# A change to a kernel

A Trainium2 kernel in raw Bass. Each change is traced through the code before it is run; then its result is given, and at the end why.

## The inputs

From the reference program:

~~~python
D_MODEL = 1024
BATCH = 1
SEQ = 128
DEPTH = 2
DEC_BATCH = 1
DEC_SEQ = 256
PAST_LEN = 128
GRID_W = 64
N_MIX = (DEPTH + 1) // 2
N_CONV = DEPTH // 2
MLA_HEADS = 8
MLA_NOPE = 64
MLA_ROPE = 32
MLA_V = 64
Q_LORA = 384
KV_LORA = 256
ROPE_BASE = 10000.0
Q_BLOCK = 128
RET_HEADS = 8
RET_DK = 64
RET_DV = 64
RET_CHUNK = 128
EVEN_SPLITS = (Q_LORA, KV_LORA, MLA_ROPE, RET_HEADS * RET_DK, RET_HEADS * RET_DK,
               RET_HEADS * RET_DV, RET_HEADS * RET_DV)
IN_EVEN = sum(EVEN_SPLITS)
MIX_WIDTH = MLA_HEADS * MLA_V + RET_HEADS * RET_DV
CONV_W = 3
D_FF = 2816
N_EXPERTS = 8
TOP_K = 2
D_FF_EXPERT = 2816
ALPHA = (2.0 * DEPTH) ** 0.25
BETA = (8.0 * DEPTH) ** -0.25
kernel_name = 'hybrid_mla_retention_shortconv_diffusion_step'
~~~

The reference program's inputs, by name, type and shape:

~~~text
x_prompt: float32 [1, 128, 1024]
x_sample: float32 [1, 256, 1024]
c: float32 [1, 1024]
cache_ckv: float32 [1, 1, 128, 256]
cache_kpe: float32 [1, 1, 128, 32]
state_ret_fwd: float32 [1, 1, 8, 64, 64]
state_ret_bwd: float32 [1, 1, 8, 64, 64]
c_ctx: float32 [1024]
w_mod: float32 [2, 1024, 6144]
b_mod: float32 [2, 6144]
ln_g: float32 [2, 2, 1024]
ln_b: float32 [2, 2, 1024]
w_in_mix: float32 [1, 1024, 2720]
q_a_gain: float32 [1, 384]
kv_a_gain: float32 [1, 256]
w_q_b: float32 [1, 384, 768]
w_kv_b: float32 [1, 256, 1024]
ret_decay_fwd: float32 [1, 8]
ret_decay_bwd: float32 [1, 8]
w_out_mix: float32 [1, 1024, 1024]
w_in_conv: float32 [1, 1024, 3072]
conv_w: float32 [1, 3, 1024]
w_out_conv: float32 [1, 1024, 1024]
ffn_gate: float32 [1, 1024, 2816]
ffn_up: float32 [1, 1024, 2816]
ffn_down: float32 [1, 2816, 1024]
router_w: float32 [1, 1024, 8]
router_b: float32 [1, 8]
exp_gate: float32 [1, 8, 1024, 2816]
exp_up: float32 [1, 8, 1024, 2816]
exp_down: float32 [1, 8, 2816, 1024]
~~~

## The kernel

This version passes the check below. Parts that the changes do not touch are left out, as marked.

~~~python
from contextlib import ExitStack
import numpy as np
import concourse.bass as bass
from concourse import mybir
from concourse.bass import ds
F32 = mybir.dt.float32
F32R = mybir.dt.float32r
I32 = mybir.dt.int32
ALU = mybir.AluOpType
ACT = mybir.ActivationFunctionType
AX = mybir.AxisListType.X
P = 128
D = 1024
KD = D // P
TILES = 3
T_ALL = TILES * P
PAST = 128
Q_LORA, KV_LORA, ROPE, NOPE, HEADS, DV = 384, 256, 32, 64, 8, 64
HD = HEADS * DV
KQ, KKV = Q_LORA // P, KV_LORA // P
IN_EVEN = Q_LORA + KV_LORA + ROPE + 4 * HD
FF = 2816
# ... lines 23 to 28 left out
C_Q, C_KV, C_PE = 0, Q_LORA, Q_LORA + KV_LORA
C_RQ = C_PE + ROPE
C_RK, C_RV, C_RG = C_RQ + HD, C_RQ + 2 * HD, C_RQ + 3 * HD
PROJ_CHUNKS = [(0, C_RQ // 2), (C_RQ // 2, C_RQ // 2), (C_RQ, 512), (C_RK, 512), (C_RV, 512), (C_RG, 512)]
RET_CHUNKS = range(2, 6)
UNIT = 2048
RAW = 3
SPLIT = 3
AHEAD = 2
PAIR = 256
PAIRS = FF // PAIR
PHASE_PAIRS = [range(0, 6), range(6, PAIRS)]
PHASE_DOWN = [[2] * len(p) for p in PHASE_PAIRS]
WIDE = 2 * PAIR
CHUNK_PAIRS = [(0, 1), (2, 3), (4, 5), (6, 7), (8, 9), (10,)]
PHASE_CHUNKS = [range(0, 3), range(3, 6)]
CHUNKS = len(CHUNK_PAIRS)
FFN_UNITS = 3 * PAIRS
GATHER_AT = FFN_UNITS - 5
MOD_CHUNKS = [(layer, v, h) for layer in (0, 1) for v in range(6) for h in (0, 1)]
MOD_FIRST = [0, 1, 2, 3]
MOD_IN_PROJ = [6, 7]
MOD_AFTER_PROJ = [8, 9]
# ... lines 52 to 62 stand in the diff
GATE_PLACE = [MOD_ORDER.index(g) for g in (4, 10, 16, 22)]
def _stream():
    out, at = [], {}
    def add(name, n, key=None):
        at[name if key is None else (name, key)] = len(out)
        out.extend((name, key, i) for i in range(n))
    def mods(chunks):
        for g in chunks:
            add("mod", 2, g)
# ... lines 72 to 78 left out
    mods(MOD_AFTER_MLA)
    for c in RET_CHUNKS:
        for h in (0, 1):
# ... lines 82 to 88 stand in the diff
        add("ffn", 1, u)
    mods([MOD_LN1])
    for n in range(12):
# ... lines 92 to 97 left out
STREAM, AT = _stream()
U_MOE = len(STREAM)
U_KV, U_QA, U_QB, U_OUT0, U_OUT1 = (AT[x] for x in ("kv", "qa", "qb", "out0", "out1"))
assert FFN_UNITS % RAW == 0 and FFN_UNITS % SPLIT == 0
def dense_unit(u):
    return AT["ffn", u]
# ... lines 104 to 138 left out
    at, cols = 0, {}
    for k, v in parts.items():
        cols[k] = (at, at + v.shape[1])
# ... lines 142 to 146 left out
def weight_unit(w, n, expert=None):
    def halves(mat, c0, width, k0, nk):
        half = (nk + 1) // 2
        src = mat.rearrange("(k p) n -> p k n", p=P)
        return [(b - a, src[:, k0 + a:k0 + b, c0:c0 + width]) for a, b in ((0, half), (half, nk))]
    def rows(mat, k0):
        src = mat.rearrange("(k p) n -> p k n", p=P)
        return [(1, src[:, k0 + a:k0 + a + 1, :]) for a in (0, 1)]
    def ffn(gate, up, down, i):
        for phase in (0, 1):
            pairs, downs = PHASE_PAIRS[phase], PHASE_DOWN[phase]
            if i < 2 * len(pairs):
                chunk = CHUNK_PAIRS[PHASE_CHUNKS[phase][i // 4]]
                c, k0 = chunk[0] * PAIR, 4 * (i % 2)
                if len(chunk) == 2:
                    return halves((gate, up)[i % 4 // 2], c, WIDE, k0, 4)
                return [(4, m.rearrange("(k p) n -> p k n", p=P)[:, k0:k0 + 4, c:c + PAIR]) for m in (gate, up)]
            i -= 2 * len(pairs)
            if i < len(downs):
                return rows(down, 2 * pairs[0] + 2 * i)
            i -= len(downs)
# ... lines 168 to 171 left out
        layer, v, half = MOD_CHUNKS[key]
# ... lines 173 to 188 left out
    name, key, _ = STREAM[n] if n < U_MOE else ("moe", None, 0)
    first, words = {"qa": (2 * HD, KQ * HD), "qb": (2 * HEADS * ROPE, KQ * HEADS * ROPE)}.get(name, (UNIT // 2, UNIT))
    if name == "proj":
        first, words = (c * PROJ_CHUNKS[key[0]][1] for c in (2, 4))
    return slice(0, first), slice(first, words)
def build(nc, t, outs):
    ctx = ExitStack()
    with ctx:
        sems = {}
        def sem(name):
            if name not in sems:
                sems[name] = ctx.enter_context(nc.semaphore(name))
            return sems[name]
        KB = 1024
# ... lines 203 to 205 left out
        ctx.enter_context(nc.sbuf_tensor("arena", [P, (arena_bytes - 64) // 4], F32))
        at = [base + 64]
# ... lines 208 to 220 left out
        R_X = region(12 * KB)
        X = place("X", [P, TILES, D], F32, R_X)
        R_H, R_G, R_P, R_Y = region(24 * KB), region(24 * KB), region(36 * KB), region(12 * KB)
# ... lines 224 to 244 left out
        hT = [place(f"hT_{x}", [P, KD, T_ALL], F32R, R_H, o * KB) for x, o in (("hi", 0), ("lo", 12))]
        tile_bytes, ret_cols = 4 * IN_EVEN, 4 * C_RQ
        ckvT = [place(f"ckvT_{x}", [P, KKV, 4 * P], F32R, R_P, ret_cols + o * KB) for x, o in (("hi", 0), ("lo", 4))]
        qnT = [place(f"qnT_{x}", [P, KQ, T_ALL], F32R, R_P, ret_cols + o * tile_bytes) for x, o in (("hi", 1), ("lo", 2))]
# ... lines 249 to 257 left out
        ln_rows = place("ln_rows", [P, 2, D], F32, R_G, 0)
# ... lines 259 to 283 left out
        m4_mid = [place(f"m4_mid_{x}", [P, 512], F32R, R_P, o * tile_bytes) for x, o in (("hi", 2), ("lo", 1))]
        gate_bias_mid = place("gate_bias_mid", [P, D], F32, R_P, 32640)
        prodT = [place(f"prodT_{x}", [P, 12, T_ALL], F32R, R_P, o * KB) for x, o in (("hi", 0), ("lo", 18))]
        byT = [place(f"byT_{x}", [P, KD, T_ALL], F32R, R_P, o * KB) for x, o in (("hi", 0), ("lo", 12))]
# ... lines 288 to 294 left out
        mixT = [place(f"mixT_{x}", [P, KD, T_ALL], F32R, R_H, o * KB) for x, o in (("hi", 0), ("lo", 12))]
# ... lines 296 to 323 left out
        ps = ctx.enter_context(nc.psum_tensor("ps", [P, 8, 512], F32))
        block = ctx.enter_context(nc.Block())
        def val(k, per, e):
            return k if e is None else e * per + k
        def act_split(act, n, e=None):
            s = n % SPLIT
            if n >= SPLIT:
                act.wait_ge(sem("w_used"), val(n - SPLIT + 1, FFN_UNITS, e))
            for part, cols in enumerate(unit_parts(n)):
                act.wait_ge(sem(f"raw_landed{n % RAW}_{part}"), val(16 * (n // RAW + 1), 16 * FFN_UNITS // RAW, e))
                nc.scalar.copy(w_hi[:, s, cols], raw[:, n % RAW, cols]).then_inc(sem("w_hi_ready"), 1)
        def dve_split(dve, n, e=None):
            s = n % SPLIT
            for part, cols in enumerate(unit_parts(n)):
                dve.wait_ge(sem("w_hi_ready"), val(2 * n + part + 1, 2 * FFN_UNITS, e))
                nc.vector.tensor_tensor(w_lo[:, s, cols], raw[:, n % RAW, cols], w_hi[:, s, cols].bitcast(F32),
# ... lines 340 to 347 stand in the diff
        class Routed:
            def __init__(self, eng, kind, name):
                self.eng, self.kind, self.name = eng, kind, name
                self.counts = [eng.alloc_register(f"{name}_count{e}") for e in range(N_EXP)]
                self.behind = [eng.alloc_register(f"{name}_{what}") for what in ("tiles", "scatters")]
# ... lines 353 to 359 left out
            def add(self, tiles):
                self.eng.reg_add(self.behind[0], self.behind[0], tiles)
                self.eng.reg_add(self.behind[1], self.behind[1], (1, 4, 6)[tiles - 1])
            def by_tiles(self, e, expert):
                eng, name = self.eng, self.name
                count, (tiles0, scat0) = self.counts[e], self.so_far()
                eng.br_lt(count, P + 1, on_true=f"{name}_one{e}", on_false=f"{name}_more{e}")
                with nc.body(f"{name}_one{e}", valid_engines=[self.kind]):
                    past = eng.mark_branch_hint_location()
                    expert(1, e, tiles0, scat0)
# ... lines 370 to 381 stand in the diff
        def split_in_loop(eng, one, u, e):
            if u + AHEAD < FFN_UNITS:
                if u:
                    one(eng, U_MOE + u + AHEAD, e)
            elif e < N_EXP - 1:
                one(eng, U_MOE + u + AHEAD, e)
        class Weights:
            def __init__(self, pe, n, e=None):
                pe.wait_ge(sem("w_ready"), val(2 * n + 2, 2 * FFN_UNITS, e))
                self.hi, self.lo = w_hi[:, n % SPLIT, :], w_lo[:, n % SPLIT, :]
            def used(self, ins):
                ins.then_inc(sem("w_used"), 1)
        def product3(out, a, b, start, stop):
            nc.tensor.matmul(out, a[0], b[0], start=start, stop=False)
            nc.tensor.matmul(out, a[0], b[1], start=False, stop=False)
            return nc.tensor.matmul(out, a[1], b[0], start=False, stop=stop)
# ... lines 398 to 401 left out
        def mod_sums(g):
            if g in MOD_MID:
                return proj[:, 2, 0:HD]
            return m4_last[MOD_LAST.index(g)][:, :] if g in MOD_LAST else m4[:, :]
        def gate_parts(g):
            return [x[:, :] for x in (m4_mid if g in MOD_MID else m4_parts)]
        ckv_dst, kpe_dst = outs[2], outs[3]
        @block.sync
        def _(sp):
            def load(n, e=None):
                for (nk, src), (part, cols) in zip(weight_unit(t, n, e), enumerate(unit_parts(n))):
# ... lines 413 to 415 left out
                    dst = raw[:, n % RAW, cols].rearrange("p (k n) -> p k n", k=nk)
# ... lines 417 to 445 left out
        def _(pool):
            step = [0]
            def chain(ins):
                step[0] += 1
                ins.then_inc(sem("pool_step"), 1)
                pool.wait_ge(sem("pool_step"), step[0])
            def get(dst, src, name):
                pool.dma_start(dst, src).then_inc(sem(name), 16)
            pool.wait_ge(sem("w_used"), 3)
            get(X[:, 0, :], t["x_prompt"][0], "x_in")
            get(X[:, 1:3, :], t["x_sample"][0].rearrange("(t p) d -> p t d", p=P), "x_in")
            pool.wait_ge(sem("w_used"), 2 * len(MOD_FIRST))
# ... lines 458 to 495 left out
            for k in range(4):
# ... lines 497 to 502 left out
                    pool.wait_ge(sem("x_full"), TILES * k)
# ... lines 504 to 507 left out
                if k < 2:
                    nl, nv = ((0, 5), (1, 2))[k]
                    pool.wait_ge(sem("post_done"), MOD_POSTS[GATE_PLACE[k] + 2])
                    get(gate_bias[:, :], t["b_mod"][nl][nv * D:(nv + 1) * D].unsqueeze(0).broadcast_to([P, D]), "gbias_in")
                for i in range(TILES):
                    if k == 3 and i == 2:
                        pool.wait_ge(sem("x_ready"), TILES * k + 1)
                        pool.wait_ge(sem("ln_rows_in"), 32 * (k + 1))
                        chain(pool.tensor_tensor(X[:, 0, :], X[:, 0, :], last_rows[:, 0, :], ALU.mult))
                        pool.tensor_tensor(X[:, 0, :], X[:, 0, :], last_rows[:, 1, :], ALU.add).then_inc(sem("y_ready0"), 1)
                    pool.wait_ge(sem("ln_var"), TILES * k + i + 1)
                    pool.tensor_tensor(mv[:, i, 3:4], mv[:, i, 2:3], cst("mhalf")[:, 0:1], ALU.pow).then_inc(sem("ln_pow"), 1)
# ... lines 520 to 543 stand in the diff
                        mm(ps[:, 6, :], st_cond[:, kc, :], w.hi[:, cols], start=kc == 0, stop=False)
                        last = mm(ps[:, 6, :], st_cond[:, kc, :], w.lo[:, cols], start=False, stop=kc == KD - 1)
                    w.used(last)
            def mod_post(g, conds=(0, 1)):
                place_ = MOD_ORDER.index(g)
                pe.wait_ge(sem("m4_ready"), place_ + 1)
                posts = MOD_POSTS[place_]
                if posts >= 1:
                    pe.wait_ge(sem("post_done"), posts)
                if g in GATES:
                    pe.wait_ge(sem("selrow_ready"), 1)
                    pe.wait_ge(sem("m4_lo"), GATES.index(g) + 1)
                    hi, lo = gate_parts(g)
# ... lines 557 to 563 left out
                            pe.wait_ge(sem("post_done"), posts + 1)
# ... lines 565 to 571 left out
            def modulations(chunks, flush=False):
                for g in chunks:
                    if pending:
                        mod_post(pending.pop())
                    mod_products(g)
                    pending.append(g)
                if flush and pending:
                    mod_post(pending.pop())
            def turn_x(k, tiles=range(TILES)):
                for i in tiles:
                    if k:
                        pe.wait_ge(sem("x_ready"), TILES * (k - 1) + i + 1)
                    for half in (0, 1):
                        for j in range(4):
                            kc = 4 * half + j
                            last = nc.tensor.transpose(ps[:, 2 * i + half, j * P:(j + 1) * P],
                                                       X[:, i, kc * P:(kc + 1) * P], ident)
                        last.then_inc(sem("xT_ready"), 1)
            def input_ready(k, i, half):
                pe.wait_ge(sem("hT_ready"), 2 * TILES * k + 2 * i + half + 1)
# ... lines 592 to 602 left out
            def begin(g):
                mod_products(g)
                pending.append(g)
# ... lines 606 to 632 left out
            pe.wait_ge(sem("post_done"), MOD_POSTS[MOD_ORDER.index(MOD_AFTER_MLA[0])])
# ... lines 634 to 731 left out
            def values(m):
                i, h = items[m]
                pe.wait_ge(sem("eT_ready"), m + 1)
                if h == 0:
                    if i == 0:
                        pe.wait_ge(sem("m4_ready"), MOD_ORDER.index(MOD_AFTER_MLA[0]) + 1)
                    elif i == 1:
                        pe.wait_ge(sem("post_done"), MOD_POSTS[MOD_ORDER.index(MOD_AFTER_MLA[0]) + 1])
                    else:
                        pe.wait_ge(sem("att_done"), 1)
                tiles = [0] if i == 0 else [1, 2, 3]
                for j, kt in enumerate(tiles):
                    v = V01[:, kt, :] if kt < 2 else V23[:, kt - 2, :]
                    last = mm(ps[:, 6 + i % 2, h * DV:(h + 1) * DV], ET[:, m % 2, j * P:(j + 1) * P],
                              v[:, h * DV:(h + 1) * DV], start=j == 0, stop=j == len(tiles) - 1)
                last.then_inc(sem("o_ready"), 1)
# ... lines 748 to 864 left out
            def turn_mix(chunks):
                for k in chunks:
                    if k >= 2:
                        pe.wait_ge(sem("mixT_ready"), k - 1)
                    for i in range(TILES):
# ... lines 870 to 896 stand in the diff
                if k == 4:
                    pe.wait_ge(sem("mix_ready"), TILES)
                    turn_mix(range(4, KD))
                if k >= 4:
                    pe.wait_ge(sem("mixT_ready"), k + 1)
# ... lines 902 to 912 stand in the diff
                single = tiles == 1
                acc = (lambda i, half: 2 + half) if single else all_banks
                def turn_prod(c):
# ... lines 916 to 923 stand in the diff
                        b = (7 if i == 2 else 6) if tiles == 3 else 6 + c % 2
                        o = (i % 2) * PAIR
# ... lines 926 to 929 left out
                for phase in (0, 1):
                    pairs = PHASE_PAIRS[phase]
                    waiting = []
                    for c in PHASE_CHUNKS[phase]:
# ... lines 934 to 952 stand in the diff
                            after_unit(u)
                            u += 1
                        waiting = list(CHUNK_PAIRS[c])
                    if not single:
                        pe.wait_ge(sem("prod_ready"), val(chunks0 + c + 1, per_chunk, e))
                    def ready(k):
# ... lines 959 to 986 stand in the diff
                for third in range(3):
                    w = Weights(pe, AT["conv", (f, third)])
                    for j in (0, 1):
                        if f:
                            pe.wait_ge(sem(("conv_c_in", "z_ready", "by_ready")[third]), 2 * (f - 1) + j + 1)
                        for k in range(KD):
                            cols = slice(k * 256 + j * P, k * 256 + (j + 1) * P)
# ... lines 994 to 1001 left out
                    if 3 * f + third in MOD_IN_CONV:
                        begin(MOD_IN_CONV[3 * f + third])
            def ready_conv(k):
                if k == 0:
# ... lines 1006 to 1016 stand in the diff
                    turn_x(3, (2,))
                for k in range(KD):
# ... lines 1019 to 1038 left out
            def gather(g, bank):
                pe.wait_ge(sem("sel_ready"), g + 1)
                for half in (0, 1):
                    cols = slice(half * 512, half * 512 + 512)
# ... lines 1043 to 1076 left out
            pe.wait_ge(sem("post_done"), MOD_POSTS[-1])
            def expert(tiles, e, tiles0, scat0):
# ... lines 1079 to 1097 left out
                def between(u):
# ... lines 1099 to 1109 left out
                            pe.wait_ge(sem("pT_lo"), val(PAIRS + PAIRS, PAIRS, e))
# ... lines 1111 to 1133 left out
        def _(act):
            split = splitter(lambda n: act_split(act, n))
            step = [0]
            def chain(ins):
# ... lines 1138 to 1150 stand in the diff
                    done = 2 * TILES * norm + n
                    cols = slice(i * P, (i + 1) * P)
                    act.wait_ge(sem("xT_ready"), done + 1)
                    if dst is None:
                        if n >= 2:
                            act.wait_ge(sem("hT_ready"), done - 1)
# ... lines 1157 to 1176 left out
            act.wait_ge(sem("post_done"), MOD_POSTS[len(MOD_FIRST)])
# ... lines 1178 to 1185 left out
                act.wait_ge(sem("w_used"), n + 1)
# ... lines 1187 to 1219 left out
                    act.wait_ge(sem("w_used"), done + 1)
# ... lines 1221 to 1243 left out
                    act.wait_ge(sem("w_used"), AT["proj", (RET_CHUNKS[chunk], half)] + 1)
# ... lines 1245 to 1296 left out
            for i in range(TILES):
                act.wait_ge(sem("ret_out"), i + 1)
                nc.scalar.copy(mix[1][:, i, :], ps[:, 3 + i, :]).then_inc(sem("ret_in"), 1)
            def mix_hi(chunks):
                for k in chunks:
                    act.wait_ge(sem("mix_turned"), k + 1)
                    nc.scalar.copy(mixT[0][:, k, :], ps[:, 6 + k % 2, 0:T_ALL]).then_inc(sem("mixT_hi"), 1)
            mix_hi(range(4))
            split(U_OUT0)
            split(U_OUT0 + 1)
            act.wait_ge(sem("small_out"), 16 * 4)
# ... lines 1308 to 1314 stand in the diff
                pairs0, chunks0 = (0, 0) if e is None else (PAIRS, CHUNKS)
                per, per_chunk = (None, None) if e is None else (PAIRS, CHUNKS)
                prod = hidden(e)
# ... lines 1318 to 1327 left out
                for phase in (0, 1):
                    waiting = []
                    for c in PHASE_CHUNKS[phase]:
                        wide = len(CHUNK_PAIRS[c]) == 2
# ... lines 1332 to 1337 left out
                                act.wait_ge(sem("w_used"), val(unit(u - 1) + 1, FFN_UNITS, e))
# ... lines 1339 to 1342 left out
                        waiting = list(CHUNK_PAIRS[c])
# ... lines 1344 to 1349 left out
            def dense_phase(phase, u):
                if phase == 0:
                    act.wait_ge(sem("w_used"), dense_unit(u - 1) + 1)
                    for i in (1, 2):
# ... lines 1354 to 1366 stand in the diff
                    split(unit)
                    for j in (0, 1):
# ... lines 1369 to 1371 left out
                        else:
                            act.wait_ge(sem("w_used"), unit + 1)
                        if third == 0:
                            if f:
                                act.wait_ge(sem("z_ready"), 2 * (f - 1) + j + 1)
                            nc.scalar.copy(conv_c[:, j, :], ps[:, m % 6, 0:T_ALL]).then_inc(sem("conv_c_in"), 1)
# ... lines 1378 to 1433 left out
                    act.wait_ge(sem("w_used"), val(expert_unit(u), FFN_UNITS, e))
# ... lines 1435 to 1446 left out
        def _(dve):
# ... lines 1448 to 1451 left out
            def chain(ins):
                step[0] += 1
                ins.then_inc(sem("dve_step"), 1)
                dve.wait_ge(sem("dve_step"), step[0])
            def mod_out(g, conds=(0, 1)):
                layer, v, half = MOD_CHUNKS[g]
                posts = MOD_POSTS[MOD_ORDER.index(g)]
                if v % 3 == 2:
                    if g in GATES:
                        hi, lo = gate_parts(g)
                        dve.wait_ge(sem("m4_ready"), MOD_ORDER.index(g) + 1)
# ... lines 1463 to 1465 left out
                    for cond in conds:
                        dve.wait_ge(sem("post_ready"), posts + cond + 1)
                        cols = slice(half * 512, half * 512 + 512)
                        bias = gate_bias_mid if g in MOD_MID else gate_bias_last if g in MOD_LAST else gate_bias
                        bank = 7 - cond if g in GATES else 7
                        tt(gate_bc[:, cond, cols], ps[:, bank, :], bias[:, cols], ALU.add).then_inc(sem("post_done"), 1)
                else:
# ... lines 1473 to 1475 left out
                    src = ps[:, 7, 0:8].rearrange("p (k c) -> p k c", c=2)
                    slot = 4 * layer + 2 * (v // 3) + v % 3
                    stt(mod_col[:, slot, 4 * half:4 * half + 4, :], src, float(v % 3), b, ALU.add, ALU.add).then_inc(sem("post_done"), 1)
            pending = []
            def modulations(chunks, flush=False):
                for g in chunks:
                    split(AT["mod", g])
                    if pending:
                        mod_out(pending.pop())
                    split(AT["mod", g] + 1)
                    pending.append(g)
                if flush and pending:
                    mod_out(pending.pop())
            def fold(k, posts):
                shift, scale = mod_col[:, 2 * (k + 1), :, :], mod_col[:, 2 * (k + 1) + 1, :, :]
                g, b = (cols1[:, 48 + 32 * v + 8 * k:56 + 32 * v + 8 * k].unsqueeze(2).broadcast_to([P, KD, 2]) for v in (0, 1))
                dve.wait_ge(sem("post_done"), posts)
                tmp = small[:, 16:32].rearrange("p (k c) -> p k c", c=2)
                chain(tt(tmp, scale, b, ALU.mult))
                chain(tt(shift, shift, tmp, ALU.add))
                tt(scale, scale, g, ALU.mult).then_inc(sem("folded"), 1)
            def full_rows(k, i):
                rows = ln_rows if k < 2 else ln_rows_late
# ... lines 1499 to 1505 stand in the diff
                    n = 2 * i + half
                    part = (slice(None), slice(4 * half, 4 * half + 4), slice(i * P, (i + 1) * P))
                    dve.wait_ge(sem("hT_hi"), 2 * TILES * norm + n + 1)
                    tt(hT[1][part], hf[:, n % 2, :, :], hT[0][part].bitcast(F32), ALU.subtract).then_inc(sem("hT_ready"), 1)
            def layer_norm(k, summed, ready):
                halves = lambda ap: ap.rearrange("p (a n) -> p a n", a=2)
                def weigh(i):
                    ready(i)
                    s, y, g = summed(i), halves(Y[:, i, :]), halves(gate_bc[:, min(i, 1), :])
                    chain(tt(y, s, g, ALU.mult))
                def moments(i):
                    if k:
                        dve.wait_ge(sem("x_full"), TILES * (k - 1) + i + 1)
                    else:
                        dve.wait_ge(sem("x_in"), 64)
                    alpha = 1.0 if k == 1 else ALPHA
                    chain(stt(X[:, i, :], X[:, i, :], alpha, Y[:, i, :], ALU.mult, ALU.add))
                    nc.vector.bn_stats(stats[:, i, 0, :], X[:, i, 0:512])
                    chain(nc.vector.bn_stats(stats[:, i, 1, :], X[:, i, 512:D]))
                    chain(nc.vector.bn_aggr(mv[:, i, 0:2], stats[:, i, :, :].rearrange("p a n -> p (a n)")))
                    ts(mv[:, i, 2:3], mv[:, i, 1:2], LN_EPS, None, ALU.add).then_inc(sem("ln_var"), 1)
                def normalise(i):
                    if k == 3 and i:
                        dve.wait_ge(sem("ln_rows_in"), 32 * (k + 1))
                        chain(stt(X[:, i, :], X[:, i, :], mv[:, i, 0:1], last_rows[:, 0, :], ALU.subtract, ALU.mult))
                        dve.wait_ge(sem("ln_pow"), TILES * k + i + 1)
                        stt(X[:, i, :], X[:, i, :], mv[:, i, 3:4], last_rows[:, 1, :], ALU.mult, ALU.add).then_inc(sem(f"y_ready{i}"), 1)
                        return
# ... lines 1534 to 1545 stand in the diff
                        dve.wait_ge(sem("acc_out"), (TILES - 1) * k + i + 1)
                    else:
                        dve.wait_ge(sem("w_used"), last_unit + 1)
# ... lines 1549 to 1551 left out
            for g, (src, o) in enumerate(((cond_hi, 0), (cond_lo, 0), (cond_hi, 8), (cond_lo, 8))):
                nc.vector.tensor_copy(st_cond[:, :, 32 * g:32 * g + 32],
                                      src[:, o:o + 8].bitcast(F32).unsqueeze(2).broadcast_to([P, KD, 32])).then_inc(sem("cond_ready"), 1)
# ... lines 1555 to 1674 left out
            def split_mod(g):
                split(AT["mod", g])
                split(AT["mod", g] + 1)
# ... lines 1678 to 1735 left out
            for m in range(6):
                if m % 2 == 0 and m >= 2:
                    dve.wait_ge(sem("ret_out"), m // 2)
                masked(m)
                if m == 1:
# ... lines 1741 to 1747 stand in the diff
                    tt(mixT[1][:, k, :], ps[:, 6 + k % 2, 0:T_ALL], mixT[0][:, k, :].bitcast(F32), ALU.subtract).then_inc(sem("mixT_ready"), 1)
            mix_lo(range(4))
            split(U_OUT0)
            for i in range(TILES):
                head_norm(i)
# ... lines 1753 to 1760 stand in the diff
                pairs0, chunks0 = (0, 0) if e is None else (PAIRS, CHUNKS)
                per, per_chunk = (None, None) if e is None else (PAIRS, CHUNKS)
                prod = hidden(e)
# ... lines 1764 to 1772 left out
                    last.then_inc(sem("pT_lo"), 1)
                u = 0
                for phase in (0, 1):
                    waiting = []
                    for c in PHASE_CHUNKS[phase]:
                        wide = len(CHUNK_PAIRS[c]) == 2
# ... lines 1779 to 1785 left out
                        dve.wait_ge(sem("w_used"), val(unit(u - 1) + 1, FFN_UNITS, e))
# ... lines 1787 to 1796 left out
                    after_phase(phase, u)
            def dense_phase(phase, u):
                if phase == 0:
# ... lines 1800 to 1806 stand in the diff
                        chain(stt(X[:, i, :], X[:, i, :], ALPHA, Y[:, i, :], ALU.mult, ALU.add))
# ... lines 1808 to 1821 stand in the diff
            for a in (0, P + 1, P + 2, T_ALL + 3):
                last = nc.vector.memset(zz[:, :, a:a + 1], 0.0)
                chain(last)
            cw = lambda tap, k: cols0[:, R_CONVW + tap * KD + k:R_CONVW + tap * KD + k + 1]
            for f in range(4):
                for third in range(3):
                    unit = AT["conv", (f, third)]
                    split(unit)
                    for j in (0, 1):
# ... lines 1831 to 1837 left out
                                dve.wait_ge(sem("w_used"), unit + 1)
# ... lines 1839 to 1849 left out
                        elif third == 2:
                            if j == 0:
                                dve.wait_ge(sem("conv_out"), 3 * f + third + 1)
                            else:
                                dve.wait_ge(sem("w_used"), unit + 1)
                            tt(conv_y[:, j, :], bank[:, 0:T_ALL], conv_y[:, j, :], ALU.mult).then_inc(sem("by_ready"), 1)
# ... lines 1856 to 1861 stand in the diff
                        mod_out(MOD_IN_CONV[n - 1])
                    if n in MOD_IN_CONV:
                        split_mod(MOD_IN_CONV[n])
            fold(2, MOD_POSTS[MOD_ORDER.index(22)])
            for g in MOD_LAST:
# ... lines 1867 to 1873 stand in the diff
            full_rows(2, 0)
            for m in range(6):
                nc.vector.memset(Y[:, m // 2, (m % 2) * 512:(m % 2) * 512 + 512], 0.0).then_inc(sem("y_added"), 1)
# ... lines 1877 to 1910 left out
            def gathered_lo(g, bank, s):
                for half in (0, 1):
                    cols = slice(s * P, (s + 1) * P)
# ... lines 1914 to 1990 left out
def kernel(**inputs):
# ... lines 1992 to 2004 left out
    outs = [nc.dram_tensor(f"out_{i}", s, mybir.dt.from_np(np.dtype(d)), kind="ExternalOutput").ap()
# ... lines 2006 to 2009 left out
~~~

## The check

Each version is built for the chip and then run in the instruction-level simulator with its race detector on. The run must end, and the outputs must be finite and agree with the reference within bounds. A version can fail by a data race, a semaphore race, a deadlock, NaN or inf, wrong values, a read of memory that it has not written, or a refusal by the build. The simulator fills memory that was never written with NaN and refuses most reads of bytes that still belong to an earlier tile.

## Change 1, to the kernel above

~~~diff
--- before.py
+++ after.py
@@ -52,11 +52,11 @@
 MOD_AFTER_MLA = [12]
 MOD_IN_RET = [4, 5, 13, 14]
 MOD_MID = MOD_AFTER_MLA + MOD_IN_RET
-MOD_LN0, MOD_LN1 = 15, 16
-MOD_IN_FFN = {1: 10, 3: 11}
+MOD_IN_FFN = {15: 10, 17: 11, 30: 15}
+MOD_LN1 = 16
 MOD_IN_CONV = {1: 17, 3: 18, 5: 19, 7: 20, 9: 21}
 MOD_LAST = [22, 23]
-MOD_ORDER = (MOD_FIRST + MOD_IN_PROJ + MOD_AFTER_PROJ + MOD_MID + [MOD_LN0] + list(MOD_IN_FFN.values()) + [MOD_LN1]
+MOD_ORDER = (MOD_FIRST + MOD_IN_PROJ + MOD_AFTER_PROJ + MOD_MID + list(MOD_IN_FFN.values()) + [MOD_LN1]
              + list(MOD_IN_CONV.values()) + MOD_LAST)
 GATES = (4, 5, 10, 11, 16, 17)
 MOD_POSTS = [sum(2 if MOD_CHUNKS[g][1] % 3 == 2 else 1 for g in MOD_ORDER[:i]) for i in range(len(MOD_ORDER) + 1)]
@@ -82,7 +82,6 @@
             add("proj", 1, (c, h))
     mods(MOD_IN_RET)
     add("out0", 4)
-    mods([MOD_LN0])
     for u in range(FFN_UNITS):
         if u in MOD_IN_FFN:
             mods([MOD_IN_FFN[u]])
@@ -340,8 +339,8 @@
                                         ALU.subtract).then_inc(sem("w_ready"), 1)
         def splitter(one):
             done = [0]
-            def upto(n):
-                while done[0] < min(n + AHEAD + 1, U_MOE + AHEAD + 1):
+            def upto(n, ahead=AHEAD):
+                while done[0] < min(n + ahead + 1, U_MOE + AHEAD + 1):
                     one(done[0])
                     done[0] += 1
             return upto
@@ -370,12 +369,12 @@
                     self.add(1)
                     eng.br(f"{name}_next{e}").branch_hint(past)
                 with nc.body(f"{name}_more{e}", valid_engines=[self.kind]):
-                    with eng.If(eng.snap(count, min_val=0, max_val=T_ALL) > 2 * P):
+                    with eng.If(eng.snap(count, min_val=0, max_val=T_ALL) < 2 * P + 1):
+                        expert(2, e, tiles0, scat0)
+                        self.add(2)
+                    with eng.Else():
                         expert(3, e, tiles0, scat0)
                         self.add(3)
-                    with eng.Else():
-                        expert(2, e, tiles0, scat0)
-                        self.add(2)
                     eng.nop()
                     eng.br(f"{name}_next{e}")
                 nc.switch_bb(f"{name}_next{e}")
@@ -520,24 +519,18 @@
                 if k == 2:
                     get(gate_bias_last[:, :], t["b_mod"][1][5 * D:6 * D].unsqueeze(0).broadcast_to([P, D]), "gbias_in")
                     get(rank_tab[:, :, :], t["ranks"].rearrange("p (a n) -> p a n", a=2), "ranks_in")
-                if k < 2:
-                    pool.wait_ge(sem("xT_ready"), 2 * TILES * (k + 2))
-                    pool.wait_ge(sem("ln_rows_in"), 32 * (k + 1))
-                    for i in range(TILES):
-                        chain(pool.tensor_tensor(X[:, i, :], X[:, i, :], ln_rows[:, 0, :], ALU.mult))
-                        pool.tensor_tensor(X[:, i, :], X[:, i, :], ln_rows[:, 1, :], ALU.add).then_inc(sem("x_full"), 1)
             pool.wait_ge(sem("small_out"), 16 * 4)
         @block.tensor
         def _(pe):
             mm = nc.tensor.matmul
             pending = []
-            def mod_products(g):
+            def mod_products(g, halves=(0, 1)):
                 place_ = MOD_ORDER.index(g)
-                if place_ >= 1:
+                if place_ >= 1 and 0 in halves:
                     pe.wait_ge(sem("m4_ready"), place_)
                     if MOD_ORDER[place_ - 1] in GATES:
                         pe.wait_ge(sem("post_done"), MOD_POSTS[place_])
-                for half in (0, 1):
+                for half in halves:
                     w = Weights(pe, AT["mod", g] + half)
                     for k in range(4):
                         kc, cols = 4 * half + k, slice(k * 512, (k + 1) * 512)
@@ -870,27 +863,49 @@
                         last = nc.tensor.transpose(ps[:, 6 + k % 2, i * P:(i + 1) * P],
                                                    mix[k // 4][:, i, (k % 4) * P:(k % 4 + 1) * P], ident)
                     last.then_inc(sem("mix_turned"), 1)
-            pe.wait_ge(sem("post_done"), MOD_POSTS[MOD_ORDER.index(MOD_LN0)])
+            pe.wait_ge(sem("post_done"), MOD_POSTS[MOD_ORDER.index(MOD_IN_FFN[15])])
             turn_mix(range(4))
-            def down(src, widths, unit, acc, tiles, first, last_phase, ready, e=None, by_tile=False):
+            def down(src, widths, unit, acc, tiles, first, last_phase, ready, e=None, by_tile=False, between=lambda: None):
+                def block(w, i, k, kk):
+                    for half in (0, 1):
+                        cols = slice(kk * D + half * 512, kk * D + half * 512 + 512)
+                        last = product3(ps[:, acc(i, half), :], [x[:, k + kk, i * P:(i + 1) * P] for x in src],
+                                        (w.hi[:, cols], w.lo[:, cols]), first and k + kk == 0,
+                                        last_phase and k + kk == sum(widths) - 1)
+                    return last
                 k = 0
-                for u, nk in enumerate(widths):
+                apart = len(widths) - (2 if by_tile else 0)
+                for u, nk in enumerate(widths[:apart]):
                     w = Weights(pe, unit + u, e)
                     for kk in range(nk):
                         ready(k + kk)
-                    tiled = by_tile and u == len(widths) - 1
-                    order = [(i, kk) for kk in range(nk) for i in range(tiles)]
-                    for i, kk in sorted(order) if tiled else order:
-                        for half in (0, 1):
-                            cols = slice(kk * D + half * 512, kk * D + half * 512 + 512)
-                            last = product3(ps[:, acc(i, half), :], [x[:, k + kk, i * P:(i + 1) * P] for x in src],
-                                            (w.hi[:, cols], w.lo[:, cols]), first and k + kk == 0,
-                                            last_phase and k + kk == sum(widths) - 1)
-                        if tiled and kk == nk - 1 and i < tiles - 1:
-                            last.then_inc(sem("acc_out"), 1)
+                    for kk in range(nk):
+                        for i in range(tiles):
+                            last = block(w, i, k, kk)
                     k += nk
                     w.used(last)
                     yield u
+                if not by_tile:
+                    return
+                both = [None, None]
+                for i in range(tiles):
+                    at = k
+                    for j, nk in enumerate(widths[apart:]):
+                        if i == 0:
+                            both[j] = Weights(pe, unit + apart + j, e)
+                            for kk in range(nk):
+                                ready(at + kk)
+                        for kk in range(nk):
+                            last = block(both[j], i, at, kk)
+                        at += nk
+                        if i == tiles - 1:
+                            both[j].used(last)
+                            if j == 0:
+                                between()
+                    if i < tiles - 1:
+                        last.then_inc(sem("acc_out"), 1)
+                yield apart
+                yield apart + 1
             def all_banks(i, half):
                 return 2 * i + half
             def ready_mix(k):
@@ -902,11 +917,12 @@
                 elif k == 0:
                     pe.wait_ge(sem("ret_in"), TILES)
                     pe.wait_ge(sem("mixT_ready"), 4)
-            for _ in down(mixT, [2] * 4, U_OUT0, all_banks, TILES, True, True, ready_mix, by_tile=True):
+            for _ in down(mixT, [2] * 4, U_OUT0, all_banks, TILES, True, True, ready_mix, by_tile=True,
+                          between=lambda: turn_x(1, (0,))):
                 pass
-            begin(MOD_LN0)
+            turn_x(1, (1,))
             def ffn(src, unit, tiles, e, before_unit=lambda u: None, before_tile=lambda u, i: None,
-                    after_unit=lambda u: None, after_phase=lambda phase: None):
+                    after_unit=lambda u: None, after_phase=lambda phase: None, between=lambda: None):
                 pairs0, chunks0 = (0, 0) if e is None else (PAIRS, CHUNKS)
                 per, per_chunk = (None, None) if e is None else (PAIRS, CHUNKS)
                 prod = hidden(e)
@@ -916,8 +932,8 @@
                     pe.wait_ge(sem("prod_ready"), val(chunks0 + min(c // 2, CHUNKS - 1) + 1, per_chunk, e))
                     cols = c % 2 * PAIR
                     prev = c - 1 if tiles == 3 else c - 2
-                    if e is None and c == 0:
-                        pe.wait_ge(sem("post_done"), MOD_POSTS[MOD_ORDER.index(MOD_LN1)])
+                    if e is None and c == PHASE_PAIRS[1][0]:
+                        pe.wait_ge(sem("post_done"), MOD_POSTS[MOD_ORDER.index(MOD_IN_FFN[30])])
                     if pairs0 + prev >= 0 and prev >= 0:
                         pe.wait_ge(sem("pT_lo"), val(pairs0 + prev + 1, per, e))
                     for i in range(tiles):
@@ -934,19 +950,32 @@
                         wide = len(CHUNK_PAIRS[c]) == 2
                         if c > PHASE_CHUNKS[phase][0]:
                             pe.wait_ge(sem("sg_ready"), val(chunks0 + c, per_chunk, e))
-                        for q in range(4 if wide else 2):
-                            half, part = q % 2, q // 2
+                        def halves(w, q, i):
+                            half, b = q % 2, q // 2 * tiles + i
+                            for k in range(4):
+                                out = ps[:, b, :] if wide else ps[:, b, :].rearrange("p (s n) -> p s n", s=2)
+                                ws = [x[:, k * WIDE:(k + 1) * WIDE] if wide else
+                                      x.rearrange("p (s k n) -> p k s n", s=2, k=4)[:, k] for x in (w.hi, w.lo)]
+                                last = product3(out, [x[:, 4 * half + k, i * P:(i + 1) * P] for x in src], ws,
+                                                half == 0 and k == 0, half == 1 and k == 3)
+                            return last
+                        first_two = e is None and c == 0
+                        if first_two:
+                            both = [None, None]
+                            for i in range(tiles):
+                                for q in (0, 1):
+                                    if i == 0:
+                                        both[q] = Weights(pe, unit(q), e)
+                                    before_tile(q, i)
+                                    last = halves(both[q], q, i)
+                                    if i == tiles - 1:
+                                        both[q].used(last)
+                            u = 2
+                        for q in range(2 if first_two else 0, 4 if wide else 2):
                             before_unit(u)
                             w = Weights(pe, unit(u), e)
                             for i in range(tiles):
-                                before_tile(u, i)
-                                b = part * tiles + i
-                                for k in range(4):
-                                    out = ps[:, b, :] if wide else ps[:, b, :].rearrange("p (s n) -> p s n", s=2)
-                                    ws = [x[:, k * WIDE:(k + 1) * WIDE] if wide else
-                                          x.rearrange("p (s k n) -> p k s n", s=2, k=4)[:, k] for x in (w.hi, w.lo)]
-                                    last = product3(out, [x[:, 4 * half + k, i * P:(i + 1) * P] for x in src], ws,
-                                                    half == 0 and k == 0, half == 1 and k == 3)
+                                last = halves(w, q, i)
                             w.used(last)
                             if waiting:
                                 turn_prod(waiting.pop(0))
@@ -959,28 +988,34 @@
                         if k % 2 == 0:
                             pe.wait_ge(sem("pT_lo"), val(pairs0 + pairs[0] + k // 2 + 1, per, e))
                     for d_ in down(prodT, PHASE_DOWN[phase], unit(u), acc, tiles, phase == 0 or not single,
-                                   phase == 1 or not single, ready, e, by_tile=e is None and phase == 1):
+                                   phase == 1 or not single, ready, e, by_tile=e is None and phase == 1,
+                                   between=between):
                         if waiting:
                             turn_prod(waiting.pop(0))
                         after_unit(u + d_)
+                        before_unit(u + d_ + 1)
                     u += len(PHASE_DOWN[phase])
                     after_phase(phase)
             def dense_phase(phase):
                 if phase == 0:
                     pe.wait_ge(sem("dense_in"), TILES)
             def dense_mods(u):
-                if 1 <= u <= 4 and pending:
+                if u - 1 in MOD_IN_FFN and pending:
                     finish()
                 if u in MOD_IN_FFN:
+                    pe.wait_ge(sem("pT_lo"), len(PHASE_PAIRS[0]) if u < 20 else PAIRS)
                     begin(MOD_IN_FFN[u])
             def dense_input(u, i):
-                if u == 0 and i < 2:
-                    turn_x(1, (0, 1) if i == 0 else (2,))
-                if u < 2:
-                    input_ready(1, i, u)
-            ffn(hT, dense_unit, TILES, None, dense_mods, dense_input, after_phase=dense_phase)
-            begin(MOD_LN1)
-            turn_x(2)
+                if i == 1 and u == 1:
+                    turn_x(1, (2,))
+                input_ready(1, i, u)
+            ffn(hT, dense_unit, TILES, None, dense_mods, dense_input, after_phase=dense_phase,
+                between=lambda: turn_x(2, (0,)))
+            turn_x(2, (1,))
+            mod_products(MOD_LN1, (0,))
+            turn_x(2, (2,))
+            mod_products(MOD_LN1, (1,))
+            pending.append(MOD_LN1)
             input_ready(2, TILES - 1, 1)
             m = 0
             for f in range(4):
@@ -1006,11 +1041,12 @@
                     pe.wait_ge(sem("by_lo"), KD)
             for g in MOD_LAST:
                 mod_products(g)
-            for _ in down(byT, [2] * 4, U_OUT1, all_banks, TILES, True, True, ready_conv, by_tile=True):
+            for _ in down(byT, [2] * 4, U_OUT1, all_banks, TILES, True, True, ready_conv, by_tile=True,
+                          between=lambda: turn_x(3, (0,))):
                 pass
             mod_post(MOD_LAST[0], (0,))
             pe.wait_ge(sem("rtr_in"), 32)
-            turn_x(3, (0, 1))
+            turn_x(3, (1,))
             for i in range(TILES):
                 pe.wait_ge(sem("hf_ready"), 3 * 2 * TILES + 2 * i + 2)
                 if i == 1:
@@ -1138,13 +1174,15 @@
                 step[0] += 1
                 ins.then_inc(sem("act_step"), 1)
                 act.wait_ge(sem("act_step"), step[0])
+            def mod_copy(g):
+                act.wait_ge(sem("w_used"), AT["mod", g] + 2)
+                dst = gate_parts(g)[0] if g in GATES else mod_sums(g)
+                nc.scalar.copy(dst, ps[:, 6, :]).then_inc(sem("m4_ready"), 1)
             def modulations(chunks):
                 for g in chunks:
                     split(AT["mod", g])
                     split(AT["mod", g] + 1)
-                    act.wait_ge(sem("w_used"), AT["mod", g] + 2)
-                    dst = gate_parts(g)[0] if g in GATES else mod_sums(g)
-                    nc.scalar.copy(dst, ps[:, 6, :]).then_inc(sem("m4_ready"), 1)
+                    mod_copy(g)
             def modulate(norm, shift, scale, dst=None):
                 for n in range(2 * TILES):
                     i, half = n // 2, n % 2
@@ -1308,7 +1346,6 @@
             mix_hi(range(4, KD))
             split(U_OUT0 + 2)
             split(U_OUT0 + 3)
-            modulations([MOD_LN0])
             act.wait_ge(sem("folded"), 1)
             modulate(1, 2, 3)
             def ffn(unit, tiles, e, splits, after_phase):
@@ -1354,13 +1391,16 @@
                         nc.scalar.copy(Y[:, i, :].rearrange("p (a n) -> p a n", a=2),
                                        ps[:, 2 * i:2 * i + 2, :]).then_inc(sem("dense_in"), 1)
             def dense_splits(u):
+                split(dense_unit(u), 1 if u in MOD_IN_FFN else AHEAD)
                 if u in MOD_IN_FFN:
-                    modulations([MOD_IN_FFN[u]])
-                split(dense_unit(u))
+                    mod_copy(MOD_IN_FFN[u])
+                    split(dense_unit(u))
             ffn(dense_unit, TILES, None, dense_splits, dense_phase)
-            modulations([MOD_LN1])
+            split(AT["mod", MOD_LN1])
+            split(AT["mod", MOD_LN1] + 1)
             act.wait_ge(sem("folded"), 2)
             modulate(2, 4, 5)
+            mod_copy(MOD_LN1)
             for f in range(4):
                 for third in range(3):
                     unit = AT["conv", (f, third)]
@@ -1499,7 +1539,7 @@
                 dve.wait_ge(sem("xT_ready"), 2 * TILES * (k + 2))
                 dve.wait_ge(sem("ln_rows_in"), 32 * (k + 1))
                 tt(X[:, i, :], X[:, i, :], rows[:, 0, :], ALU.mult).then_inc(sem("x_scaled"), 1)
-                dve.wait_ge(sem("x_scaled"), TILES * (k - 2) + i + 1)
+                dve.wait_ge(sem("x_scaled"), TILES * k + i + 1)
                 tt(X[:, i, :], X[:, i, :], rows[:, 1, :], ALU.add).then_inc(sem("x_full"), 1)
             def input_lo(norm, i):
                 for half in (0, 1):
@@ -1534,12 +1574,23 @@
                     dve.wait_ge(sem("ln_pow"), TILES * k + i + 1)
                     ts(X[:, i, :], X[:, i, :], mv[:, i, 0:1], mv[:, i, 3:4], ALU.subtract, ALU.mult).then_inc(sem("x_ready"), 1)
                 def follow(i):
-                    if k < 2:
-                        input_lo(k + 1, i)
+                    input_lo(k + 1, i)
                 weigh(0), moments(0)
                 weigh(1), normalise(0), moments(1)
-                weigh(2), normalise(1), follow(0), moments(2)
-                follow(1), normalise(2), follow(2)
+                if k == 0:
+                    normalise(1), follow(0)
+                    split(dense_unit(1), 0)
+                    weigh(2), follow(1), moments(2), normalise(2), follow(2)
+                elif k == 1:
+                    normalise(1)
+                    weigh(2), follow(0), moments(2), follow(1), normalise(2)
+                    split(AT["mod", MOD_LN1] + 1, 0)
+                    follow(2)
+                elif k == 2:
+                    normalise(1)
+                    weigh(2), moments(2), normalise(2)
+                else:
+                    weigh(2), normalise(1), moments(2), normalise(2)
             def sums_ready(k, last_unit):
                 def wait(i):
                     if i < TILES - 1:
@@ -1741,7 +1792,7 @@
                     mod_out(MOD_IN_RET[2])
                     split_mod(MOD_IN_RET[3])
             mod_out(MOD_IN_RET[3])
-            fold(0, MOD_POSTS[MOD_ORDER.index(MOD_LN0)])
+            fold(0, MOD_POSTS[MOD_ORDER.index(MOD_IN_FFN[15])])
             def mix_lo(chunks):
                 for k in chunks:
                     dve.wait_ge(sem("mixT_hi"), k + 1)
@@ -1753,8 +1804,7 @@
             split(U_OUT0 + 1)
             mix_lo(range(4, KD))
             split(U_OUT0 + 2)
-            split(U_OUT0 + 3)
-            split_mod(MOD_LN0)
+            split(U_OUT0 + 3, 1)
             acc = lambda i: ps[:, 2 * i:2 * i + 2, :]
             layer_norm(0, acc, sums_ready(0, U_OUT0 + 3))
             def ffn(unit, tiles, e, splits, after_phase):
@@ -1800,7 +1850,8 @@
                     dve.wait_ge(sem("w_used"), dense_unit(u - 1) + 1)
                     nc.vector.tensor_copy(Y[:, 0, :].rearrange("p (a n) -> p a n", a=2), acc(0)).then_inc(sem("dense_in"), 1)
                     dve.wait_ge(sem("dense_in"), TILES)
-                    dve.wait_ge(sem("post_done"), MOD_POSTS[MOD_ORDER.index(MOD_LN1)])
+                    mod_out(MOD_IN_FFN[17])
+                    dve.wait_ge(sem("post_done"), MOD_POSTS[MOD_ORDER.index(MOD_IN_FFN[30])])
                     dve.wait_ge(sem("x_full"), TILES)
                     for i in range(TILES):
                         chain(tt(Y[:, i, :], Y[:, i, :], gate_bc[:, min(i, 1), :], ALU.mult))
@@ -1808,14 +1859,15 @@
             def dense_splits(u):
                 if u in MOD_IN_FFN:
                     split_mod(MOD_IN_FFN[u])
-                split(dense_unit(u))
-                if u == 1:
-                    mod_out(MOD_LN0)
-                    fold(1, MOD_POSTS[MOD_ORDER.index(MOD_LN0) + 1])
-                elif u - 1 in MOD_IN_FFN:
-                    mod_out(MOD_IN_FFN[u - 1])
+                split(dense_unit(u), 1 if u == FFN_UNITS - 1 else AHEAD)
+                if u == 16:
+                    mod_out(MOD_IN_FFN[15])
+                elif u == 31:
+                    mod_out(MOD_IN_FFN[30])
+                    fold(1, MOD_POSTS[MOD_ORDER.index(MOD_LN1)])
+                elif 6 <= u < 6 + TILES:
+                    full_rows(0, u - 6)
             ffn(dense_unit, TILES, None, dense_splits, dense_phase)
-            split_mod(MOD_LN1)
             layer_norm(1, acc, sums_ready(1, dense_unit(FFN_UNITS - 1)))
             spans = ((0, 0, P), (P + 2, P, 2 * P))
             zz = zpad[:, :, :]
@@ -1856,6 +1908,8 @@
                             dve.wait_ge(sem("by_hi"), k + 1)
                             tt(byT[1][:, k, :], conv_y[:, j, :], byT[0][:, k, :].bitcast(F32), ALU.subtract).then_inc(sem("by_lo"), 1)
                     n = 3 * f + third
+                    if n in (2, 4, 6):
+                        full_rows(1, n // 2 - 1)
                     if n == 0:
                         mod_out(MOD_LN1)
                     elif n - 1 in MOD_IN_CONV:
@@ -1867,7 +1921,7 @@
                 split(AT["mod", g])
                 split(AT["mod", g] + 1)
             for u in range(4):
-                split(U_OUT1 + u)
+                split(U_OUT1 + u, AHEAD if u < 3 else 1)
             layer_norm(2, acc, sums_ready(2, U_OUT1 + 3))
             split(U_MOE)
             mod_out(MOD_LAST[0], (0,))
~~~

### Trace

1. The hunks, in order.
- Constants: g=10, 11, 15 go to dense units 15, 17, 30. `MOD_LN0` goes.
- `_stream`: the LN0 units go.
- `splitter`: gains `ahead`.
- Routed branch: test inverted, bodies swapped.
- Pool: the X row scaling for k<2 is removed.
- `mod_products`: gains `halves`.
- `down`: the last two units run tile by tile, with `between`; touches `acc_out`, `w_used`, banks 0-5.
- PE ffn: units 0 and 1 run tile by tile; `turn_prod` waits move; `before_unit` is also called in `down`.
- PE tail: `turn_x` is split over tiles.
- ACT: `mod_copy` is separate and the splits are reordered.
- DVE: `full_rows` takes k=0, 1; `layer_norm`, `mod_out` and `fold` move.

2. Stream and order. Phase 0 has units 0-11 wide and 12-17 down; phase 1 has 18-27 and 28-32, total 33. `MOD_ORDER` becomes ...12,4,5,13,14,10,11,15,16,17... `GATES` order still matches. `fold(0)` uses slots 2,3 (g=6..9), all posted. `fold(1)` uses slots 4,5 (g=12..15); it follows `mod_out(15)` at u=31 and waits for the posts before 16. Pool's `GATE_PLACE[1] + 2` is index(15), so `gate_bias` is reloaded only after 10 and 11 are posted.

3. Weight ring, out0. Splitting n needs unit n-3 used. PE now holds out0_2 and out0_3 until tile 2. DVE `split(U_OUT0 + 3, 1)` reaches ffn0, which needs out0_1 used: free. ACT's split reaches ffn1, needing out0_2, released before `between()`. `between` waits for `x_ready` 1; DVE gives it after `weigh(0), moments(0), weigh(1), normalise(0)`, which need `acc_out` 1, 2, `x_in` 64 and Pool's pow. No cycle.

4. Does `modulate(1)` overwrite mixT while PE reads it? hT and mixT share R_H at offsets 0 and 12 KB with the same shape. ACT writes columns 0:128 after `xT_ready` 7; PE is then reading columns 256:384. Tile 0 matmuls precede the transposes, and MATMULs complete in program order as the Trainium skill's TensorE page says. Tile 1 is turned after the whole `down`. The column slices `i*P` keep them apart.

5. DVE k=0: `follow(0)`, then `split(dense_unit(1), 0)`, then `weigh(2)`. ACT has split ffn1 before modulating, so PE tile 0 can run both units. Bank b=i: bank 0 is overwritten after `input_ready(1,0,0)`, meaning ACT has read it. Bank 1 follows `input_ready(1,0,1)`; bank 2 follows tile 1's. `turn_x(1,(2,))` into banks 4,5 waits for `x_ready` 3, after `weigh(2)` read them. Unit 2 uses banks 3-5 after `input_ready(1,2,1)`. This is ordered.

6. Does `start` in one bank disturb another group? Each tile has its own bank, unit 0 starts and unit 1 stops. In `down` only k=0 starts. The sums are unchanged.

7. Modulation 10. `before_unit(15)` follows unit 14. `pT_lo` 6 needs turns of pairs 4,5, issued at d_=0,1. Bank 6 is then free. The stream is m10a, m10b, 15, 16, m11a, m11b, 17. ACT `split(15,1)` reaches 16, needing m10a used; `mod_copy` needs m10b; then m11a needs m10b. DVE at 16 splits to m11b, needing 15 used, then `mod_out(10)` supplies `m4_lo`. PE's `finish` comes after `w.used` of 15. It closes.

8. Modulation 11. `begin(11)` waits for 10's posts. `before_unit(18)` finishes it after unit 17, needing `m4_lo` from DVE. DVE reaches `mod_out(MOD_IN_FFN[17])` after `dense_in` 3, fed by ACT and DVE copies that need only unit 17 used. `turn_prod(6)` waits for the posts before 15, so banks 6,7 are protected. The second `before_unit(18)` finds `pending` empty.

9. Modulation 15. At 30, `pT_lo` 11 is reached after the turn at d_=0. Post in bank 7 at 31, `mod_out` at DVE u=31, after unit 30 is used. Unit 31's split reaches m16a, needing 30. Unit 32 uses ahead 1, again m16a, so DVE enters `layer_norm(1)` while 31 and 32 are held. ACT's split at 32 needs 31, released at tile 2; DVE tiles 0,1 need nothing of ACT.

10. Layer norm 1. PE: `turn_x(2,(0,))` needs `x_ready` 4; tile 1 needs 5, issued before `follow(0)`. `mod_products(16,(0,))` has m16a ready and releases it; ACT's `split(m16b)` reaches conv unit 1, needing m16a. ACT then modulates, so `follow(0)` and `follow(1)` pass and `normalise(2)` gives `x_ready` 6. PE turns tile 2; DVE splits m16b before `follow(2)`. Suspected cycle absent. Bank 6 waits for `m4_ready` of 15.

11. `full_rows`. Removed Pool waits were `xT_ready` and `ln_rows_in`; both stand in `full_rows`. `x_scaled` is 3k+i+1: 1-3 at u=6..8, 4-6 at n=2,4,6, 7 on for k=2. A k=2 base left at k-2 would have passed early; the line was changed. `dense_phase` waits for `x_full` 3, already given at u=8. `moments` of k=2 needs 6, given at n=6. Pool's reload for k=1 waits `x_full` 3. What else lies in R_G is left out, so later reads of `ln_rows` cannot be fully checked.

12. Out1. `split(U_OUT1 + 3, 1)` mirrors step 3. `acc_out` is 5, 6. `turn_x(3,(0,))` waits for `x_ready` 7; `weigh(0)` has read banks 0,1. The destination of `modulate` for norm 3 is left out; byT is still read for tile 2 then.
Correction: for k=3, `turn_x` waits TILES*2+0+1 = 7, and `normalise(0)` of k=2 is indeed the seventh increment.

13. Experts. `before_tile` is no longer called there, and `before_unit` is called also in `down`. The expert call is left out; `GATHER_AT` = 28 lies in the down units, where only `after_unit` ran before, which suggests `between(u)` is `after_unit`. The branch `< 2 * P + 1` gives 2 tiles for 129..256, otherwise 3: same meaning.

14. Forecast: no cycle, race or wrong count follows from the printed lines. The riskiest new access is hT tile 0 written over mixT during out0, closed by disjoint columns `i * P`; next is the held-weights ring, closed by ahead 1. Unseen aliasing in R_G and the norm 3 destination keep some doubt. A pass is expected.

Verdict before the run: it passes the check (chance of passing: 80 in 100).

### Result

The version failed with a data race.

~~~text
RaceCondition: Single-core race (core 0)
WRITE(w_hi_50) without proper synchronization with prior op READ(w_hi_50) which is PE instruction #2034, but this WRITE is only synchronized with PE instructions through #2017.
Prior Instruction I-4198 :  PE Matmult out=[dt.float32@ps_set+1024:[[4096, 128], [1, 512]]] in=[dt.float32r@w_hi_50_set:[[6144, 128], [1, 512]], dt.float32r@prodT_lo_119_set+2432:[[4608, 128], [1, 128]]] start_tensor_calc=False stop_tensor_calc=False tile_size=(128, 128) tile_position=(0, 0) 
Current Instruction I-33639 : ACT TensorCopy wait:S[raw_landed0_0]>=352 out=[dt.float32r@w_hi_50_set:[[6144, 128], [1, 1024]]] in=[dt.float32@raw_49_set:[[6144, 128], [1, 1024]]]  update:S[w_hi_ready]++1
~~~

## Trying a fix

The blocked write is ACT's split into `w_hi` slot 0; its `raw_landed0_0` wait of 352 is 16 * 22, so n = 63. Its ring wait covers unit 60. The earlier PE read takes `prodT_lo` offset 2432 = 6 * 384 + 128, bank 2: k = 6, tile 1, dense unit 15. `down` numbers that weight `unit + u`, the place of unit 12 plus 3. The new `MOD_IN_FFN` keys 15, 17 and 30 put two modulation units before each inside the down runs, so `AT["ffn", 15]` lies two further on. PE therefore reads modulation 10's slot, likely unit 60, after its release. Phase 1 slips equally from unit 30, also in the held pair. A repair must look up each down unit's own stream place; moving modulations would undo the change.

~~~diff
--- before.py
+++ after.py
@@ -877,5 +877,5 @@
                 apart = len(widths) - (2 if by_tile else 0)
                 for u, nk in enumerate(widths[:apart]):
-                    w = Weights(pe, unit + u, e)
+                    w = Weights(pe, unit(u), e)
                     for kk in range(nk):
                         ready(k + kk)
@@ -893,5 +893,5 @@
                     for j, nk in enumerate(widths[apart:]):
                         if i == 0:
-                            both[j] = Weights(pe, unit + apart + j, e)
+                            both[j] = Weights(pe, unit(apart + j), e)
                             for kk in range(nk):
                                 ready(at + kk)
@@ -918,5 +918,5 @@
                     pe.wait_ge(sem("ret_in"), TILES)
                     pe.wait_ge(sem("mixT_ready"), 4)
-            for _ in down(mixT, [2] * 4, U_OUT0, all_banks, TILES, True, True, ready_mix, by_tile=True,
+            for _ in down(mixT, [2] * 4, lambda d: U_OUT0 + d, all_banks, TILES, True, True, ready_mix, by_tile=True,
                           between=lambda: turn_x(1, (0,))):
                 pass
@@ -988,5 +988,5 @@
                         if k % 2 == 0:
                             pe.wait_ge(sem("pT_lo"), val(pairs0 + pairs[0] + k // 2 + 1, per, e))
-                    for d_ in down(prodT, PHASE_DOWN[phase], unit(u), acc, tiles, phase == 0 or not single,
+                    for d_ in down(prodT, PHASE_DOWN[phase], lambda d: unit(u + d), acc, tiles, phase == 0 or not single,
                                    phase == 1 or not single, ready, e, by_tile=e is None and phase == 1,
                                    between=between):
@@ -1042,5 +1042,5 @@
             for g in MOD_LAST:
                 mod_products(g)
-            for _ in down(byT, [2] * 4, U_OUT1, all_banks, TILES, True, True, ready_conv, by_tile=True,
+            for _ in down(byT, [2] * 4, lambda d: U_OUT1 + d, all_banks, TILES, True, True, ready_conv, by_tile=True,
                           between=lambda: turn_x(3, (0,))):
                 pass
~~~

Each down product now waits for and reads the slot of its own stream unit, so slot, release count and ring wait agree at units 15 to 17 and 30 to 32. `u` is unchanged until the generator ends, so the lambda stays right; out0, out1 and the experts keep their numbers. No semaphore count changes. The run stopped at unit 15, so a later fault in layer norm 1, the convolution or the experts may still show; a pass is more likely than not. Chance of passing: 74 in 100.

The patched version passed the check.

The pass bears out the stream mapping and shows no second fault; the patched version was not run on a chip. The patch cures: PE names the unit that it reads, with no wait added and none of the change taken back. The try's "No semaphore count changes" holds for the increments; the `w_ready` counts that PE waits for rise at units 15 to 17 and 30 to 32. The phase 1 slip, mended by the lookup and the held pair's line, was never shown failing alone. "the experts keep their numbers" rests on the left-out definition of `expert_unit`.

## Why change 1 failed

The deciding rule is the code's: `w_used` n+1 frees unit n's slot, so each reader must name its own n, for its slot and for its `w_ready` wait. Before the change, insertions at 1 and 3 left all down units consecutive. A chip would be harmed: by the code, PE multiplies with another unit's weights or a half-overwritten slot.

The trace in hindsight. Step 7 went wrong. It wrote the order "m10a, m10b, 15, 16, m11a, m11b, 17" and concluded "It closes", assuming that PE's down unit 15 looks up that same entry. Step 1 listed the `down` hunk, but no step evaluated `unit + u` or `unit + apart + j`. With `return AT["ffn", u]` and the printed call `unit(u)`, the slip was visible before the run.

Steps 8 and 9 have the same gap. Unit 17 is four positions off. In phase 1, unit(28)+2 is m15a rather than unit 30, and `both` for 31 and 32 is two off. Their ring arguments counted releases correctly but never which slot PE reads.

Step 6's "The sums are unchanged" is false for units 15-17 and 30-32. Step 14's "no cycle, race or wrong count follows from the printed lines" is false for the same reason. The failing run stopped before the later slips; the patched version removes them by the same mapping.

To carry over. When units are inserted into a shared weight stream, evaluate every consumer's index at the first unit after each insertion. Base-plus-offset arithmetic holds only while the range stays consecutive.
